# A change to a kernel

A Trainium2 kernel in Tile. Each change is traced through the code before it is run; then its result is given, and at the end why.

## The inputs

From the reference program:

~~~python
D_MODEL = 1024
BATCH = 1
SEQ = 256
DEPTH = 2
CHUNK = 64
MEM_LEN = 256
Q_BLOCK = 128
N_MIXERS = 2
DA_HEADS = 6
DA_HEAD_DIM = 64
DA_WIDTH = DA_HEADS * 2 * DA_HEAD_DIM
HG_HEADS = 6
HG_KEY_DIM = 128
HG_VAL_DIM = 128
HG_KEY_WIDTH = HG_HEADS * HG_KEY_DIM
HG_VAL_WIDTH = HG_HEADS * HG_VAL_DIM
MEM_HEADS = 4
MEM_HEAD_DIM = 64
MEM_WIDTH = MEM_HEADS * MEM_HEAD_DIM
MIX_WIDTH = DA_WIDTH + MEM_WIDTH
D_FF_DENSE = 2816
N_EXPERTS = 8
TOP_K = 2
D_FF_EXPERT = 3584
EPS = 1e-6
MASK_VALUE = -1e30
N_A = (DEPTH + 1) // 2
N_B = DEPTH // 2
F32 = jnp.float32
RET_HEADS = 4
RET_DK = 256
RET_DV = 512
RET_CHUNK = 128
MLA_HEADS = 8
MLA_NOPE = 128
MLA_ROPE = 64
MLA_V = 128
MLA_Q_RANK = 256
MLA_KV_RANK = 256
ATTN_Q_BLOCK = 128
MOBA_HEADS = 16
MOBA_DH = D_MODEL // MOBA_HEADS
MOBA_BLOCK = 256
MOBA_TOPK = 3
MOBA_Q_CHUNK = 32
ROPE_THETA = 10000.0
LN_EPS = 1e-5
RMS_EPS = 1e-6
NEG = -1e30
DN_ALPHA = (2.0 * DEPTH) ** 0.25
DN_BETA = (8.0 * DEPTH) ** -0.25
N_ODD = DEPTH // 2
def setup_inputs(seed=0):
    out = dict(first_inputs(seed))
    for name, value in second_inputs(seed + 1).items():
        if name != "x":
            out[name + "_2"] = value
    for name, value in third_inputs(seed + 2).items():
        if name != "x":
            out[name + "_3"] = value
    return out
def setup_inputs(seed=0):
    import zlib
    import numpy as np
    out = dict(_drawn_inputs(seed))
    spreads = {}
    factors = {'a_mem_norm': 8.0,
     'b_out_norm': 3.324,
     'b_mem_norm': 8.0,
     'q_norm_even_2': 8.0,
     'kv_norm_even_2': 8.0,
     'norm_post_3': 2.958,
     'mlstm_conv_b_3': 2.692}
    for name, (base, spread) in spreads.items():
        noise = np.random.default_rng([zlib.crc32(name.encode()), seed]).standard_normal(out[name].shape)
        drawn = base * np.exp(spread * noise) if base else spread * noise
        out[name] = __import__('jax').numpy.asarray(drawn.astype(out[name].dtype))
    for name, factor in factors.items():
        out[name] = (out[name] * factor).astype(out[name].dtype)
    return out
~~~

## The kernel

This version passes the check below. Parts that the changes do not touch are left out, as marked.

~~~python
import math
from contextlib import ExitStack
import numpy as np
import concourse.bass as bass
import concourse.tile as tile
from concourse import mybir
from concourse._compat import with_exitstack
F32 = mybir.dt.float32
FR = mybir.dt.float32r
BF = mybir.dt.bfloat16
I32 = mybir.dt.int32
U32 = mybir.dt.uint32
# ... lines 13 to 16 left out
MUL, ADD, SUB, MAX, MIN = ALU.mult, ALU.add, ALU.subtract, ALU.max, ALU.min
P = 128
S = 256
D = 1024
# ... lines 21 to 23 left out
def constants():
    i = np.arange(P)
    c = {}
    c["ident"] = f32(np.eye(P))
# ... lines 28 to 64 left out
class Kern:
    def __init__(self, ctx, tc, ins, cst, out):
# ... lines 67 to 69 left out
        self.V, self.A, self.G, self.T = nc.vector, nc.scalar, nc.gpsimd, nc.tensor
        self.n = 0
        mk = lambda name, bufs, **k: ctx.enter_context(tc.tile_pool(name=name, bufs=bufs, **k))
        self.cp = mk("cp", 1)
        self.xp = mk("xp", 1)
        self.wp = mk("wp", 1)
        self.kp = mk("kp", 1)
        self.sm = mk("sm", 4)
        self.tp = mk("tp", 1)
        self.ps = mk("ps", 1, space=bass.MemoryType.PSUM)
# ... lines 80 to 86 stand in the diff
        if not self.spreading:
            self.spreading = True
            for _ in range(min(n, len(self.later))):
                self.later.pop(0)()
            self.spreading = False
    def nm(self, s="t"):
        self.n += 1
        return f"{s}{self.n}"
    def small(self, n, dtype=F32, tag=None):
        return self.sm.tile([P, n], dtype, name=self.nm("s"), tag=tag or f"s{n}", bufs=6)
    def w2(self, shape=(P, 512), dtype=F32, tag="w2", bufs=None):
        return self.tp.tile(list(shape), dtype, name=self.nm("w"), tag=tag, bufs=bufs or self.NW)
    def bank(self, tag, shape=(P, 512), dtype=F32):
        return self.ps.tile(list(shape), dtype, name=self.nm("p"), tag="mm" if tag == "mm" else "q", bufs=4)
    def load(self, dst, src, eng=None):
        (eng or self.nc.sync).dma_start(dst, src)
    def const(self, name, pool=None, shape=None, dtype=F32):
        t = (pool or self.cp).tile(list(shape or self.c[name].shape), dtype, name=self.nm("c"))
        self.load(t, self.c[name])
        return t
    def bcast(self, src, n, pool, eng=None):
        t = pool.tile([P, n], F32, name=self.nm("b"))
        self.load(t, bass.AP(tensor=src.tensor, offset=src.offset, ap=[[0, P], [1, n]]), eng)
        return t
    def setup(self):
        self.ident = self.const("ident")
        self.gains = {}
        self.mem = self.load_mem()
    def load_mem(self):
        mem = self.big("kl", (P, 2, D))
        for m in range(2):
            self.load(mem[:, m], self.i["mem"][0, m * P:(m + 1) * P, :])
        return mem
    def columns(self, specs, pool=None):
# ... lines 121 to 130 left out
        for g in groups:
            tot = g[-1][3] + g[-1][2]
            r = self.w2((P, P))
            for key, ap, n, at in g:
                self.load(r[at:at + n, :], bass.AP(tensor=ap.tensor, offset=ap.offset, ap=[[P, n], [1, P]]))
            pt = self.bank("tp")
            self.T.transpose(pt[:, :tot], r[:tot, :], self.ident[:tot, :tot])
            t = pool.tile([P, tot], F32, name=self.nm("g"))
            self.V.tensor_copy(t, pt[:, :tot])
            for key, ap, n, at in g:
                self.gains[key] = t[:, at:at + n]
    def rsq(self, v, scale=1.0, eps=0.0, mk=None):
        V = self.V
        n = v.shape[1]
        h, y, t = (mk() if mk else self.small(n, tag=f"r{n}") for _ in range(3))
        V.tensor_scalar(y, v, float(scale), float(eps), op0=MUL, op1=ADD)
        V.tensor_scalar(h, y, -0.5, None, op0=MUL)
        V.tensor_scalar(y.bitcast(I32), y.bitcast(I32), 1, None, op0=ALU.arith_shift_right)
# ... lines 149 to 163 left out
    def ktile(self):
        a = self.kp.tile([P, 8, S], FR, name=self.nm("kh"), tag="kh", bufs=self.NK)
        b = self.kp.tile([P, 8, S], FR, name=self.nm("kl"), tag="kl", bufs=self.NK)
        return a, b
    def big(self, which, shape, dtype=F32):
        return self.kp.tile(list(shape), dtype, name=self.nm("big"), tag=which, bufs=self.NK)
    def to_k(self, src, nk, kt, k0=0, gain=None, bias=None, scale=1.0):
        hi, lo = kt
        step = 1 if gain is not None else 2
        for k in range(0, nk, step):
            kk = min(step, nk - k)
            pt = self.bank("tp")
            pv = pt.rearrange("p (k t) -> p k t", t=S)
            for j in range(kk):
                for m in range(2):
                    self.T.transpose(pv[:, j, m * P:(m + 1) * P], src[:, m, (k + j) * P:(k + j + 1) * P], self.ident)
            h, l = hi[:, k0 + k:k0 + k + kk], lo[:, k0 + k:k0 + k + kk]
            if bias is not None:
# ... lines 182 to 188 left out
            elif gain is not None:
# ... lines 190 to 192 left out
            elif scale != 1.0:
                self.A.activation(h, pv[:, :kk], AF.Copy, scale=scale)
                self.V.scalar_tensor_tensor(l, pv[:, :kk], scale, h.bitcast(F32), op0=MUL, op1=SUB)
            else:
                self.A.activation(h, pv[:, :kk], AF.Copy)
                self.V.tensor_tensor(l, pv[:, :kk], h.bitcast(F32), SUB)
    def slot(self):
        pool, n = self.added
        self.turn = (self.turn + 1) % (self.NRAW + n)
# ... lines 202 to 209 stand in the diff
            wi = ap.shape[1]
            self.load(rv[:, :, at:at + wi], ap.rearrange("(k p) c -> p k c", p=P))
# ... lines 212 to 217 stand in the diff
        lo = self.wp.tile([P, 2048], FR, name=self.nm("wlo"), tag="wlo", bufs=self.NLO)[:, :n]
        self.A.activation(hi, raw, AF.Copy)
        self.V.tensor_tensor(lo, raw, hi.bitcast(F32), SUB)
        self.spread(self.pace)
        return hi.rearrange("p (k c) -> p k c", k=nk), lo.rearrange("p (k c) -> p k c", k=nk)
    def linear(self, kts, nkt, parts, w, ms=((0, P), (P, P)), bias=None, k_first=0):
        out = [self.bank("mm") for _ in ms]
        step = max(1, min(nkt, 2048 // w))
        if bias is not None:
            for o, (a, n) in zip(out, ms):
                self.T.matmul(o[:n, :w], self.ones2[:, :n], bias, start=True, stop=False)
        for k0 in range(0, nkt, step):
            nk = min(step, nkt - k0)
            wh, wl = self.weights([ap[k0 * P:(k0 + nk) * P, :] for ap in parts], nk, w)
            for o, (a, n) in zip(out, ms):
                for k in range(nk):
                    kh, kl = kts[(k0 + k) // 8]
                    kk = (k0 + k) % 8
                    first, last = k0 + k == 0 and bias is None, k0 + k == nkt - 1
                    self.T.matmul(o[:n, :w], kh[:, kk, a:a + n], wh[:, k], start=first, stop=False)
                    self.T.matmul(o[:n, :w], kh[:, kk, a:a + n], wl[:, k], start=False, stop=False)
                    self.T.matmul(o[:n, :w], kl[:, kk, a:a + n], wh[:, k], start=False, stop=last)
        return out
    def linear_fm(self, kt, ap):
        wh, wl = self.weights([ap], 8, S)
        o = self.bank("mm", (P, 2, S))
        for b in range(2):
            sl = slice(b * P, (b + 1) * P)
            for k in range(8):
                self.T.matmul(o[:, b], wh[:, k, sl], kt[0][:, k], start=(k == 0), stop=False)
                self.T.matmul(o[:, b], wh[:, k, sl], kt[1][:, k], start=False, stop=False)
                self.T.matmul(o[:, b], wl[:, k, sl], kt[0][:, k], start=False, stop=(k == 7))
        return o
    def split_bias(self):
        b = self.w2((120, 124))
        hi = self.w2((120, 124), FR, tag="w1", bufs=2)
        self.load(b, self.i["b_in_3"][0].rearrange("(r c) -> r c", r=120))
        self.V.tensor_copy(hi, b)
        self.V.tensor_tensor(b, b, hi.bitcast(F32), SUB)
        dp = self.ctx.enter_context(self.tc.tile_pool(name="dp", bufs=1, space=bass.MemoryType.DRAM))
        self.brow = dp.tile([2, 14880], F32, name="brow")
        self.load(self.brow[0].rearrange("(r c) -> r c", r=120), hi.bitcast(F32))
        self.load(self.brow[1].rearrange("(r c) -> r c", r=120), b)
    def bias_rows(self, cols):
        r = self.p3.tile([2, 512], FR, name=self.nm("br"), tag="br", bufs=2)
        at = 0
        for c, w in cols:
            self.load(r[:, at:at + w].bitcast(F32), self.brow[:, c:c + w])
            at += w
        return r[:, :at]
    def residual(self, kts, nkt, W):
        for n in range(2):
            o = self.linear(kts, nkt, [W[:, n * 512:(n + 1) * 512]], 512)
            for m in range(2):
                xs = self.x[:, m, n * 512:(n + 1) * 512]
                self.V.tensor_tensor(xs, xs, o[m], ADD)
    def softmax_rows(self, s, G, p, sums):
        nb = self.small(G)
        self.V.tensor_reduce(nb, s, AX.X, MAX, negate=True)
        for g in range(G):
            self.A.activation(p[:, g], s[:, g], AF.Exp, bias=nb[:, g:g + 1], accum_out=sums[:, g:g + 1])
    def causal(self, m, heads, po, dv, sums):
        nk = P * (m + 1)
        G = 512 // nk
        T = self.T
        for h0 in range(0, len(heads), G):
            hs = heads[h0:h0 + G]
            n = len(hs)
            s = self.bank("at", (P, G, nk))
            for j, (qk, _) in enumerate(hs):
                for i, (q, k) in enumerate(qk):
                    T.matmul(s[:, j], q[:, m * P:(m + 1) * P], k[:, :nk], start=(i == 0), stop=False)
                T.matmul(s[:, j, m * P:], self.identb, self.causal_b, start=False, stop=True)
            p = self.w2((P, G, nk))
            self.softmax_rows(s[:, :n], n, p, sums[:, h0:h0 + n])
# ... lines 293 to 296 left out
    def mem_attention(self, kT, v, qT, cat, at):
        for m in range(2):
            o = self.bank("at")
            rr = self.small(4)
            for j in range(2):
                s = self.bank("at", (P, 2, S))
                sl = slice(64 * j, 64 * j + 64)
                for b in range(2):
                    self.T.matmul(s[:, b], qT[sl, b, m * P:(m + 1) * P], kT[sl, b, :], start=True, stop=True)
                p = self.w2((P, 2, S))
                sums = self.small(2)
                self.softmax_rows(s, 2, p, sums)
                self.V.reciprocal(rr[:, j:4:2], sums)
# ... lines 310 to 318 left out
    def transposed(self, blocks, eng=None, bufs=None, tag="w2"):
        pt = self.bank("tp", (P, 4, P))
        for j, b in enumerate(blocks):
            self.T.transpose(pt[:, j], b, self.ident)
# ... lines 323 to 329 left out
    def mem_side(self, pool, gain, W):
        mem = self.mem or self.load_mem()
        self.mem = None
        r = self.rsq(self.sumsq(mem, D), 1.0 / D, 1e-6)
        mk = self.ktile()
        self.to_k(mem, 8, mk, gain=self.gains[gain])
# ... lines 336 to 344 left out
    def fm(self, src, nb, dst, scale=None, offs=None):
        offs = offs or [b * P for b in range(nb)]
        for b0 in range(0, nb, 2):
# ... lines 348 to 350 left out
            for b in range(n):
                for m in range(2):
                    self.T.transpose(pv[:, b, m * P:(m + 1) * P], src[:, m, offs[b0 + b]:offs[b0 + b] + P], self.ident)
            if scale is None:
# ... lines 355 to 357 left out
    def block1_mix_a(self):
        I, V, A, T, tc = self.i, self.V, self.A, self.T, self.tc
        with tc.tile_pool(name=self.nm("pa"), bufs=1) as pool:
            W = I["a_w_in"][0]
            self.added = (pool, 1)
            kT_m, v_m = self.mem_side(pool, "a_mem_norm", I["a_w_mem_kv"][0])
            for m in range(2):
                self.load(self.x[:, m], I["x"][0, m * P:(m + 1) * P, :])
            dist = self.const("dist", pool)
            lv = pool.tile([P, 4, 64], F32, name="lamv")
            for j, n in enumerate(("a_lam_q1", "a_lam_k1", "a_lam_q2", "a_lam_k2")):
                ap = I[n]
                self.load(lv[:, j], bass.AP(tensor=ap.tensor, offset=ap.offset, ap=[[0, P], [1, 64]]))
# ... lines 371 to 380 left out
            xk = self.ktile()
            self.to_k(self.x, 8, xk, gain=self.gains["a_norm_mix"])
            rstd = self.rsq(self.sumsq(self.x, D), 1.0 / D, 1e-6)
            ck = self.ktile()
            rq = self.small(2)
            V.tensor_scalar(rq, rstd, 0.125, None, op0=MUL)
            o = self.linear([xk], 8, [W[:, 2304:2560]], 256)
# ... lines 388 to 395 left out
            for g in range(3):
# ... lines 397 to 400 left out
                for j in range(3):
                    c0 = 768 * j + S * g
                    o = self.linear([xk], 8, [W[:, c0:c0 + S]], S)
                    t = v if j == 2 else qk[j]
                    for m in range(2):
                        A.activation(t[:, m], o[m][:, :S], AF.Copy, scale=(rq if j == 0 else rstd)[:, m:m + 1])
# ... lines 407 to 409 left out
                for m in range(2):
                    nk = P * (m + 1)
                    sb = self.big("kh" if m == 0 else "kl", (P, 2, 2, S))
                    for j in range(2):
                        s = self.bank("at", (P, 2, S))
                        sl = slice(64 * j, 64 * j + 64)
                        for h in range(2):
                            T.matmul(s[:, h, :nk], qT[sl, h, m * P:(m + 1) * P], kT[sl, h, :nk], start=True, stop=True)
                        for h in range(2):
                            slope = 2.0 ** (-8.0 * (2 * g + h + 1) / 6)
                            V.scalar_tensor_tensor(sb[:, h, j, :nk], dist[:, m, :nk], -slope, s[:, h, :nk],
# ... lines 421 to 423 left out
                    nb, sums = self.small(4), self.small(4)
                    for h in range(2):
                        V.tensor_reduce(nb[:, 2 * h:2 * h + 2], sb[:, h, :, :nk], AX.X, MAX, negate=True)
                        for j in range(2):
                            A.activation(sb[:, h, j, :nk], sb[:, h, j, :nk], AF.Exp, bias=nb[:, 2 * h + j:2 * h + j + 1],
                                         accum_out=sums[:, 2 * h + j:2 * h + j + 1])
                    r = self.small(4)
                    V.reciprocal(r, sums)
                    V.tensor_copy(r0, r[:, 0:4:2])
                    aa = self.w2((P, 2, S))
                    for h in range(2):
                        cf = self.small(1)
                        V.scalar_tensor_tensor(cf, sums[:, 2 * h:2 * h + 1], neglam, r[:, 2 * h + 1:2 * h + 2],
                                               op0=MUL, op1=MUL)
                        V.scalar_tensor_tensor(aa[:, h, :nk], sb[:, h, 1, :nk], cf, sb[:, h, 0, :nk], op0=MUL, op1=ADD)
# ... lines 439 to 445 left out
            self.residual([ck], 8, I["a_w_out"][0])
            self.added = (None, 0)
    def head_rms(self, po, H, r0, gain, dst, gate=None):
        V, A = self.V, self.A
# ... lines 450 to 453 left out
        if r0 is not None:
# ... lines 455 to 457 left out
        if r0 is not None:
            V.tensor_tensor(f, f, r0, MUL)
        for h in range(H):
            V.scalar_tensor_tensor(dst[:, h * P:(h + 1) * P], po[:, h * P:(h + 1) * P], f[:, h:h + 1],
                                   gain if gate is None else gate[:, h * P:(h + 1) * P], op0=MUL, op1=MUL)
    def block1_dense(self):
        I, V, A = self.i, self.V, self.A
        W, Wd = I["dense_w_gate_up"][0], I["dense_w_down"][0]
        F = 2816
        xk = self.ktile()
        self.to_k(self.x, 8, xk, gain=self.gains["dense_norm"])
        rstd = self.rsq(self.sumsq(self.x, D), 1.0 / D, 1e-6)
        hk = [self.ktile() for _ in range(3)]
        self.swiglu([xk], W, F, rstd, hk, ((0, P), (P, P)))
        self.residual(hk, F // P, Wd)
    def swiglu(self, kts, W, F, rstd, hk, ms):
        V, A, T = self.V, self.A, self.T
        f = 0
        while f < F:
            w = min(512, F - f)
            nb = w // P
            go = self.linear(kts, 8, [W[:, f:f + w]], w, ms)
            uo = self.linear(kts, 8, [W[:, F + f:F + f + w]], w, ms)
            for m, (a, n) in enumerate(ms):
                sg = self.w2((P, 512))
                sc = 1.0 if rstd is None else rstd[:n, m:m + 1]
                A.activation(sg[:n, :w], go[m][:n, :w], AF.Silu, scale=sc)
                V.scalar_tensor_tensor(sg[:n, :w], uo[m][:n, :w], sc, sg[:n, :w], op0=MUL, op1=MUL)
                pt = self.bank("tp", (P, 4, P))
                for b in range(nb):
                    T.transpose(pt[:, b, :n], sg[:n, b * P:(b + 1) * P], self.ident[:n, :n])
                k0 = f // P
                b = 0
                while b < nb:
                    kt, kk = hk[(k0 + b) // 8], (k0 + b) % 8
                    e = min(nb - b, 8 - kk)
                    h, l = kt[0][:, kk:kk + e, a:a + n], kt[1][:, kk:kk + e, a:a + n]
                    A.activation(h, pt[:, b:b + e, :n], AF.Copy)
                    V.tensor_tensor(l, pt[:, b:b + e, :n], h.bitcast(F32), SUB)
                    b += e
            f += w
    def block1_mix_b(self):
        I, V, A, T, G, tc = self.i, self.V, self.A, self.T, self.G, self.tc
        with tc.tile_pool(name=self.nm("pb"), bufs=1) as pool:
            W = I["b_w_in"][0]
            stage = self.big("kh", (P, 2, 8, P))
            self.load(stage, self.c["levels"])
            levels = self.big("kl", (P, 2, 8, P), FR)
            V.tensor_copy(levels, stage)
            stage = self.big("kh", (P, 7 * 64 + P))
            self.load(stage, self.c["levsel"])
# ... lines 509 to 513 left out
            xk = self.ktile()
            self.to_k(self.x, 8, xk, gain=self.gains["b_norm_mix"])
            rstd = self.rsq(self.sumsq(self.x, D), 1.0 / D, 1e-6)
            rq = self.small(2)
            V.tensor_scalar(rq, rstd, 0.125, None, op0=MUL)
            ck = self.ktile()
            fz = self.big("kh", (P, 2, 768))
            kk = self.big("kl", (P, 2, 768))
            for n in range(2):
                o = self.linear([xk], 8, [W[:, 768 + 384 * n:768 + 384 * (n + 1)]], 384)
                for m in range(2):
                    sl = slice(384 * n, 384 * (n + 1))
                    z, k = fz[:, m, sl], kk[:, m, sl]
                    A.activation(z, o[m][:, :384], AF.Copy, scale=rstd[:, m:m + 1])
                    A.activation(k, z, AF.Abs)
                    A.activation(k, k, AF.Exp, scale=-1.0)
            o = self.linear([xk], 8, [W[:, 3072:3328]], S)
# ... lines 531 to 533 left out
            ln = self.big("kh", (P, 2, 768))
# ... lines 535 to 538 left out
            fh = self.big("kh", (P, 2, 768), FR)
# ... lines 540 to 547 left out
            for g in range(3):
# ... lines 549 to 552 left out
                o = self.linear([xk], 8, [W[:, c0:c0 + S], W[:, 1536 + c0:1536 + c0 + S]], 512)
                for m in range(2):
                    A.activation(q[:, m], o[m][:, :S], AF.Copy, scale=rstd[:, m:m + 1])
                    A.activation(v[:, m], o[m][:, S:], AF.Copy, scale=rstd[:, m:m + 1])
                o = self.linear([xk], 8, [W[:, 2304 + c0:2304 + c0 + S]], S)
                for m in range(2):
                    A.activation(gt[:, m], o[m][:, :S], AF.Copy, scale=rstd[:, m:m + 1])
# ... lines 560 to 570 left out
                for h in range(2):
                    at = pool.tile([P, 3, P], F32, name=self.nm("at"), tag="at", bufs=2)
                    ats.append(at)
                    V.memset(at, 0.0)
                    fs = slice(c0 + h * P, c0 + (h + 1) * P)
                    for half in range(2):
                        e = pool.tile([P, 2, 4, P], F32, name=self.nm("e"), tag="e", bufs=2)
                        for m in range(2):
                            d = self.bank("at", (P, 4, P))
                            for f in (fh, fl):
                                T.matmul(d, f[:, m, fs], levels[:, m, 4 * half:4 * half + 4], start=f is fh, stop=f is fl)
# ... lines 582 to 602 left out
                    for m in range(2):
                        ts = slice(m * P, (m + 1) * P)
# ... lines 605 to 609 left out
                for h, at in enumerate(ats):
                    hs = slice(h * P, (h + 1) * P)
# ... lines 612 to 617 left out
            self.residual([ck], 8, I["b_w_out"][0])
    def moe(self):
        I, V, A, T, G, tc = self.i, self.V, self.A, self.T, self.G, self.tc
        E, F = 8, 3584
        with tc.tile_pool(name=self.nm("pe"), bufs=1) as pool:
# ... lines 623 to 625 left out
            self.load(rt, I["moe_router"][0].rearrange("(k p) e -> p k e", p=P))
            gr = self.big("kl", (P, D))
            self.load(gr, bass.AP(tensor=I["moe_norm"].tensor, offset=I["moe_norm"].offset, ap=[[0, P], [1, D]]))
            gain = self.gains["moe_norm"]
            V.tensor_tensor(rt, rt, gain.unsqueeze(2).to_broadcast([P, 8, E]), MUL)
            lp = [self.bank("mm") for _ in range(2)]
            for k in range(0, 8, 2):
                pt = self.bank("tp", (P, 2, S))
                for j in range(2):
                    for m in range(2):
                        T.transpose(pt[:, j, m * P:(m + 1) * P], self.x[:, m, (k + j) * P:(k + j + 1) * P], self.ident)
# ... lines 637 to 641 left out
            rstd = self.rsq(self.sumsq(self.x, D), 1.0 / D, 1e-6)
            sel = pool.tile([P, 2, E], F32, name="sel")
            cmb = pool.tile([P, 2, E], F32, name="cmb")
            for m in range(2):
                lg, mx, fx = self.small(E), self.small(8), self.small(8)
                ix = self.small(8, U32, tag="ix")
                V.tensor_scalar(lg, lp[m][:, :E], rstd[:, m:m + 1], None, op0=MUL)
# ... lines 649 to 674 left out
            V.tensor_copy(mi, most)
            t = self.big("kh", (P, 2, D))
            th, tl = (pool.tile([P, 2, D], FR, name=self.nm("t")) for _ in range(2))
            for m in range(2):
                V.scalar_tensor_tensor(t[:, m], self.x[:, m], rstd[:, m:m + 1], gr, op0=MUL, op1=MUL)
                A.activation(th[:, m], t[:, m], AF.Copy)
# ... lines 681 to 690 stand in the diff
        V, A, T = self.V, self.A, self.T
        pool, th, tl, sel, cmb, rk, iota = self.moe_state
        def places():
            g = pool.tile([P, 2, 2, P], FR, name=self.nm("g"), tag="g", bufs=2)
            for m in range(2):
                for j in range(2):
                    V.tensor_scalar(g[:, m, j], iota[:, base:base + P], rk[:, m, e + j:e + j + 1], sel[:, m, e + j:e + j + 1],
# ... lines 698 to 708 left out
        def back(j):
            gf = out["g"].bitcast(F32)
            pt = self.bank("tp", (P, 4, P))
            for m in range(2):
                T.transpose(pt[:, m], gf[:, m, j], self.ident)
# ... lines 714 to 722 left out
    def expert_slots(self, base):
        I, V, A, T, G = self.i, self.V, self.A, self.T, self.G
        E, F = 8, 3584
        got = {}
        for f in self.gather(0, base, got):
            f()
        for e in range(E):
            j = e % 2
            if j == 0:
                cur, got = got, {}
            elif e < E - 1:
                self.later += self.gather(e + 1, base, got)
            self.pace = 1
            W, Wd = I["moe_w_gate_up"][0, e], I["moe_w_down"][0, e]
            xk = tuple(t[:, :, j * P:(j + 1) * P] for t in cur["x"])
            gT, w = cur["back", j]
            hk = [self.ktile() for _ in range(2)]
            halves = [(a[:, :, s:s + P], b[:, :, s:s + P]) for a, b in hk for s in (0, P)]
            self.swiglu([xk], W, F, None, halves, ((0, P),))
            for n in range(2):
                o = self.linear(halves, F // P, [Wd[:, n * 512:(n + 1) * 512]], 512, ((0, P),))[0]
                yh, yl = self.w2(dtype=FR), self.w2(dtype=FR)
                A.activation(yh, o, AF.Copy, scale=w)
                V.scalar_tensor_tensor(yl, o, w, yh.bitcast(F32), op0=MUL, op1=SUB)
                def scatter(m, n=n, yh=yh, yl=yl, gT=gT):
                    o = self.bank("tp")
                    T.matmul(o, gT[:, m], yh, start=True, stop=False)
                    T.matmul(o, gT[:, m], yl, start=False, stop=True)
                    xs = self.x[:, m, n * 512:(n + 1) * 512]
                    V.tensor_tensor(xs, xs, o, ADD)
                self.later += [lambda m=m, f=scatter: f(m) for m in range(2)]
            if e == E - 1:
                self.spread(len(self.later))
        self.pace = 0
    def angles(self):
        I, V, A = self.i, self.V, self.A
        self.cos = self.bp.tile([P, 2, 160], F32, name="cos")
        self.sin = self.bp.tile([P, 2, 160], F32, name="sin")
        inv = self.w2((P, 160))
        c = self.c["inv"]
        self.load(inv, bass.AP(tensor=c.tensor, offset=c.offset, ap=[[0, P], [1, 160]]))
        pi = self.small(2, I32, tag="posi")
        self.load(pi, I["positions_2"][0].rearrange("(m p) -> p m", p=P))
# ... lines 766 to 770 left out
        big = 12582912.0
# ... lines 772 to 775 left out
        V.tensor_scalar(k, a, 1.0 / two_pi, big, op0=MUL, op1=ADD)
        V.tensor_scalar(k, k, -big, None, op0=ADD)
# ... lines 778 to 786 left out
        V, G = self.V, self.G
# ... lines 788 to 797 left out
        self.A.activation(dst, o, AF.Copy, scale=scale)
        th = self.w2((P, n))
        self.A.activation(th, dst, AF.Tanh, scale=0.5)
        self.V.scalar_tensor_tensor(dst, th, 1.0, dst, op0=ADD, op1=MUL)
    def block2_even(self):
        I, V, A, T, G, tc = self.i, self.V, self.A, self.T, self.G, self.tc
        W = I["w_in_even_2"][0]
        fn = self.big("kl", (P, D))
        self.load(fn, bass.AP(tensor=I["final_norm"].tensor, offset=I["final_norm"].offset, ap=[[0, P], [1, D]]))
        with tc.tile_pool(name=self.nm("pv"), bufs=1) as pool:
            f4 = lambda *sh: pool.tile([P, *sh], F32, name=self.nm("f"), tag="f4", bufs=6)
            f2 = lambda *sh: pool.tile([P, *sh], F32, name=self.nm("f"), tag="f2", bufs=4)
            xk = self.ktile()
            self.to_k(self.x, 8, xk, gain=self.gains["final_norm"])
            rstd = pool.tile([P, 2], F32, name="rstd")
            V.tensor_copy(rstd, self.rsq(self.sumsq(self.x, D), 1.0 / D, 1e-6))
# ... lines 814 to 817 left out
            for m in range(2):
                A.activation(lat[:, m], o[m], AF.Copy, scale=rstd[:, m:m + 1])
            mg = self.big("kh", (P, 2, D))
# ... lines 821 to 823 left out
            for w in (384, 352, 352):
                o = self.linear([xk], 8, [W[:, at:at + w]], w)
                for m in range(2):
                    c = 64 if at == 6656 else 0
                    if c:
                        A.activation(kpe[:, m, 64:], o[m][:, :64], AF.Copy, scale=rstd[:, m:m + 1])
                    g0 = at + c - 6720
                    self.gate(o[m][:, c:w], mg[:, m, g0:g0 + w - c], rstd[:, m:m + 1])
# ... lines 832 to 841 left out
            self.to_k(lat, 2, lk, 0, gain=self.gains["q_norm"])
            self.to_k(lat[:, :, S:], 2, lk, 2, gain=self.gains["kv_norm"])
# ... lines 844 to 852 left out
            for hf in range(2):
# ... lines 854 to 859 left out
                kv = self.big("kl", (P, 2, D))
# ... lines 861 to 876 left out
                for m in range(2):
# ... lines 878 to 880 left out
                    sums, r = self.small(4), self.small(4)
                    self.causal(m, heads, po, P, sums)
                    V.reciprocal(r, sums)
                    V.tensor_scalar(r, r, 0.5, None, op0=MUL)
                    for h in range(4):
                        hs = slice(h * P, (h + 1) * P)
# ... lines 887 to 890 left out
            self.load(dec, self.c["decay"])
            rk = self.small(2, tag="rk")
            V.tensor_scalar(rk, rstd, 1.0 / 16, None, op0=MUL)
            ckr = [self.ktile() for _ in range(2)]
            for h in range(4):
                qk, v, gt = f4(2, 2, S), f4(2, 512), f4(2, 512)
                o = self.linear([xk], 8, [W[:, S * h:S * (h + 1)], W[:, 1024 + S * h:1024 + S * (h + 1)]], 512)
                for m in range(2):
                    A.activation(qk[:, m, 0], o[m][:, :S], AF.Copy, scale=rstd[:, m:m + 1])
# ... lines 900 to 911 left out
                o = self.linear([xk], 8, [W[:, 2048 + 512 * h:2048 + 512 * (h + 1)]], 512)
                for m in range(2):
                    A.activation(v[:, m], o[m], AF.Copy, scale=rstd[:, m:m + 1])
                o = self.linear([xk], 8, [W[:, 4096 + 512 * h:4096 + 512 * (h + 1)]], 512)
                for m in range(2):
                    self.gate(o[m], gt[:, m], rstd[:, m:m + 1])
# ... lines 918 to 926 left out
                for m in range(2):
# ... lines 928 to 935 left out
                    V.bn_aggr(mv, st)
                    f = self.rsq(mv[:, 1:2], 1.0, 1e-5)
                    nb = self.small(1)
                    V.tensor_scalar(f, f, 0.5, None, op0=MUL)
                    V.scalar_tensor_tensor(nb, mv[:, 0:1], -1.0, f, op0=MUL, op1=MUL)
                    A.activation(cat[:, m], po, AF.Identity, scale=f, bias=nb)
# ... lines 942 to 948 stand in the diff
            o = self.linear(kts, nkt, [W[:, n * 512:(n + 1) * 512]], 512)
            for m in range(2):
                xs = self.x[:, m, n * 512:(n + 1) * 512]
                self.V.scalar_tensor_tensor(xs, xs, alpha, o[m], op0=MUL, op1=ADD)
    def post_norm(self, i, split=True):
        I, V = self.i, self.V
        gb = self.big("kl", (P, 2, D))
        for j, n in enumerate(("ln_g_2", "ln_b_2")):
            ap = I[n][i]
            self.load(gb[:, j], bass.AP(tensor=ap.tensor, offset=ap.offset, ap=[[0, P], [1, D]]))
        for m in range(2):
            xm = self.x[:, m]
            st, mv = self.small(12), self.small(2)
            for j in range(2):
                V.bn_stats(st[:, 6 * j:6 * j + 6], xm[:, 512 * j:512 * (j + 1)])
            V.bn_aggr(mv, st)
            f = self.rsq(mv[:, 1:2], 1.0, 1e-5)
            V.scalar_tensor_tensor(xm, xm, mv[:, 0:1], gb[:, 0], op0=SUB, op1=MUL)
            V.scalar_tensor_tensor(xm, xm, f, gb[:, 1], op0=MUL, op1=ADD)
        if split:
            xk = self.ktile()
            self.to_k(self.x, 8, xk)
            return xk
    def block2_odd(self, xk):
        I, V, A, T, G, tc = self.i, self.V, self.A, self.T, self.G, self.tc
        W = I["w_in_odd_2"][0]
        with tc.tile_pool(name=self.nm("po"), bufs=1) as pool:
# ... lines 976 to 982 left out
            for g in range(2):
                rot = []
                for j in range(2):
                    t, r = f4(2, 512), f4(2, 512)
                    c0 = 1024 * j + 512 * g
                    o = self.linear([xk], 8, [W[:, c0:c0 + 512]], 512)
# ... lines 989 to 997 left out
                for b0 in range(0, 4, 2):
                    pt = self.bank("tp", (P, 2, S))
                    for b in range(2):
                        for m in range(2):
                            T.transpose(pt[:, b, m * P:(m + 1) * P], rot[0][:, m, (b0 + b) * P:(b0 + b + 1) * P], self.ident)
# ... lines 1003 to 1006 left out
                o = self.linear([xk], 8, [W[:, c0:c0 + 512]], 512)
                for m in range(2):
                    A.activation(v[:, m], o[m], AF.Copy)
                o = self.linear([xk], 8, [W[:, c0 + 1024:c0 + 1536]], 512)
# ... lines 1011 to 1013 left out
                for m in range(2):
# ... lines 1015 to 1017 left out
                    sums, r = self.small(8), self.small(8)
                    self.causal(m, heads, po, 64, sums)
                    V.reciprocal(r, sums)
                    V.tensor_scalar(r, r, 0.5, None, op0=MUL)
                    V.tensor_tensor(cat[:, m].rearrange("p (h e) -> p h e", h=8), po.rearrange("p (h e) -> p h e", h=8),
                                    r.unsqueeze(2).to_broadcast([P, 8, 64]), MUL)
# ... lines 1024 to 1030 stand in the diff
        self.V.tensor_copy(self.identb, self.ident)
        cz = self.w2((P, P))
        self.load(cz, self.c["causal"])
        self.causal_b = self.cp.tile([P, P], BF, name="causalb")
        self.V.tensor_copy(self.causal_b, cz)
        self.ones2 = self.cp.tile([2, P], FR, name="ones2")
        self.V.memset(self.ones2.bitcast(F32), 1.0)
        b = I["b_in_3"][0]
        W = I["mlstm_conv_w_3"][0]
        dw = I["conf_dw_w_3"][0]
        specs = [(n, I[n], 8) for n in ("b_norm_mix", "b_mem_norm", "dense_norm", "moe_norm", "final_norm")]
        specs += [("q_norm", I["q_norm_even_2"], 2), ("kv_norm", I["kv_norm_even_2"], 2),
                  ("c", I["c_3"], 8), ("b_ada", I["b_ada_3"], 24), ("norm_pre", I["norm_pre_3"], 8),
                  ("norm_post", I["norm_post_3"], 8), ("pe", I["nsa_cmp_pe_3"], 64),
                  ("b_a", b[0:2048], 16), ("b_b", b[5128:8200], 24), ("b_c", b[8200:9736], 12),
                  ("b_cks", b[9736:9992], 2), ("b_ckw", b[10248:10504], 2), ("cw_b", I["mlstm_conv_b_3"], 16),
                  ("cw", W, 64), ("dw_b", I["conf_dw_b_3"], 8), ("cln_g", I["conf_ln_g_3"], 8),
                  ("cln_b", I["conf_ln_b_3"], 8), ("dw0", dw[0:16], 128), ("dw1", dw[16:31], 120)]
# ... lines 1049 to 1062 stand in the diff
            A.activation(r[:1], o[:1], AF.Copy)
# ... lines 1064 to 1072 stand in the diff
        bias = self.bias_rows(cols)
        return self.linear([self.hk], 8, [I["w_in_3"][0][:, a:a + n] for a, n in cols], sum(n for _, n in cols), bias=bias)
    def branch(self, i, yk, mk=None):
        I, V, A, G = self.i, self.V, self.A, self.G
        for n in range(2):
            sl = slice(n * 512, (n + 1) * 512)
            o = self.tm(11808 + 1024 * i + 512 * n, 512)
# ... lines 1080 to 1082 left out
            o = self.linear([yk], 8, [I["w_branch_3"][0, i][:, sl]], 512)
            for m in range(2):
                if i == 0:
                    V.scalar_tensor_tensor(self.merged[:, m, sl], th[m], 1.0, o[m], op0=ADD, op1=MUL)
                else:
                    V.scalar_tensor_tensor(th[m], th[m], 1.0, o[m], op0=ADD, op1=MUL)
                    (V if mk else G).tensor_tensor(self.merged[:, m, sl], self.merged[:, m, sl], th[m], ADD)
            if mk:
# ... lines 1091 to 1096 stand in the diff
            A.activation(xn[:, m], self.x[:, m], AF.Square, accum_out=ss)
            rstd = self.rsq(ss, 1.0 / D, 1e-6)
# ... lines 1099 to 1104 stand in the diff
            yk = self.mlstm()
            self.merged = self.big("kl", (P, 2, D))
            self.branch(0, yk)
            state = self.nsa_in()
            self.pace = 0
            self.spread(len(self.later))
            yk2 = self.nsa(*state)
            self.pace = 1
            yk = self.conformer_out(u)
            self.pace = 2
            self.branch(1, yk)
            self.pace = 0
            self.spread(len(self.later))
            gnp = self.big("kh", (P, D))
            for n in range(2):
                b = self.w2((P, 4, P))
                A.activation(b, self.ada[:, 16 + 4 * n:20 + 4 * n].unsqueeze(2).to_broadcast([P, 4, P]), AF.Copy)
                pt = self.bank("tp", (P, 4, P))
                for j in range(4):
                    T.transpose(pt[:, j], b[:, j], self.ident)
# ... lines 1125 to 1135 left out
            for m in range(2):
                s1 = self.small(1)
                V.tensor_tensor(s1, ss[:, 2 * m:2 * m + 1], ss[:, 2 * m + 1:2 * m + 2], ADD)
                f = self.rsq(s1, 1.0 / D, 1e-6)
                t = self.big("kl", (P, D))
                for n in range(2):
                    sl = slice(n * 512, (n + 1) * 512)
                    V.scalar_tensor_tensor(t[:, sl], outs[n][m], f, gnp[:, sl], op0=MUL, op1=MUL)
                    V.tensor_tensor(t[:, sl], t[:, sl], self.x[:, m, sl], ADD)
                    self.load(self.out[0, m * P:(m + 1) * P, sl], t[:, sl])
    def mlstm(self):
        I, V, A, T, G, pool = self.i, self.V, self.A, self.T, self.G, self.p3
# ... lines 1148 to 1150 left out
        self.load(tri, self.c["tri"])
# ... lines 1152 to 1157 left out
        cw, cb = self.gains["cw"], self.gains["cw_b"]
        self.mlstm_weights(self.tm(5120, 8), tri, wt, em)
        for h in range(4):
# ... lines 1161 to 1163 left out
            self.load(nq, bass.AP(tensor=ap.tensor, offset=ap.offset, ap=[[0, P], [1, S]]))
# ... lines 1165 to 1177 left out
            for j in range(2):
                o = self.linear_fm(self.hk, I["w_in_3"][0][:, 1024 * j + S * h:1024 * j + S * (h + 1)])
                for b in range(2):
                    kb = 8 * j + 2 * h + b
                    A.activation(ci[:, 2 * j + b, 3:], o[:, b], AF.Identity, bias=self.gains["b_a"][:, kb:kb + 1])
# ... lines 1183 to 1192 left out
            for m in range(2):
                nk = P * (m + 1)
                s = self.bank("at")
                for b in range(2):
                    T.matmul(s[:, :nk], u[:, b, m * P:(m + 1) * P], u[:, 2 + b, :nk], start=(b == 0), stop=(b == 1))
# ... lines 1198 to 1223 left out
        V, A, T, pool = self.V, self.A, self.T, self.p3
# ... lines 1225 to 1229 left out
        A.activation(t, t, AF.Exp, scale=-1.0)
        A.activation(t, t, AF.Ln, bias=1.0)
        V.scalar_tensor_tensor(lf, lf, 0.0, t, op0=MIN, op1=SUB)
# ... lines 1233 to 1260 left out
        A.activation(em, em, AF.Exp, scale=-1.0)
# ... lines 1262 to 1265 left out
    def conformer_in(self):
        I, V, A, G, pool = self.i, self.V, self.A, self.G, self.p3
        W = I["w_in_3"][0]
# ... lines 1269 to 1293 left out
    def conformer_out(self, u):
        I, V, A, T = self.i, self.V, self.A, self.T
        W = I["w_in_3"][0]
# ... lines 1297 to 1332 left out
    def nsa_in(self):
        I, V, A, T, G, pool = self.i, self.V, self.A, self.T, self.G, self.p3
        W = I["w_in_3"][0]
# ... lines 1336 to 1390 left out
        qT = self.big("kh", (P, 8, S))
        for g in range(4):
            o = self.linear_fm(self.hk, W[:, 8200 + S * g:8200 + S * (g + 1)])
# ... lines 1394 to 1397 left out
        for c0, n in ((9736, "b_cks"), (10248, "b_ckw")):
            o = self.linear_fm(self.hk, W[:, c0:c0 + S])
            k = f2(2, S)
            for g in range(2):
                A.activation(k[:, g], o[:, g], AF.Identity, bias=self.gains[n][:, g:g + 1])
# ... lines 1403 to 1413 left out
    def nsa(self, kcmp, vcmp, qT, ks, v, ga):
        I, V, A, T, G, pool = self.i, self.V, self.A, self.T, self.G, self.p3
# ... lines 1416 to 1418 left out
        self.load(cmask, self.c["cmask"])
        yk = []
        def compressed(g, m, hc):
# ... lines 1422 to 1428 left out
            nb, sums, r = self.small(4), self.small(4), self.small(4)
# ... lines 1430 to 1433 left out
            V.tensor_reduce(sums, p, AX.X, ADD)
            V.tensor_scalar(r, sums, 1e-30, None, op0=MAX)
# ... lines 1436 to 1438 left out
            for h in range(4):
                T.transpose(pt[:16, h], p[:, h], self.ident)
# ... lines 1441 to 1447 left out
        def full(g, m, hc, w):
# ... lines 1449 to 1452 left out
            sums, r = self.small(4), self.small(4)
            self.causal(m, heads, po, P, sums)
            V.reciprocal(r, sums)
            V.tensor_tensor(r, r, gsl[:, :, 1 + w], MUL)
            for h in range(4):
                hs = slice(h * P, (h + 1) * P)
# ... lines 1459 to 1465 left out
        for g in range(2):
# ... lines 1467 to 1474 left out
            self.later.append(first)
            for m in range(2):
                self.later.append(lambda g=g, m=m, at=at: compressed(g, m, at["hc"]))
                for w in range(2):
                    self.later.append(lambda g=g, m=m, w=w, at=at: full(g, m, at["hc"], w))
            self.later.append(lambda g=g, at=at: gated(g, at["hc"], at["z"]))
        return yk
    def start(self):
        I = self.i
        self.columns([("a_mem_norm", I["a_mem_norm"], 8), ("a_norm_mix", I["a_norm_mix"], 8)])
    def finish(self):
        self.load(self.out[0].rearrange("(m p) d -> p m d", p=P), self.x)
    def run(self, phases=None):
        do = lambda p: phases is None or p in phases
        tc = self.tc
        self.start()
        with tc.tile_pool(name="bp", bufs=1) as self.bp:
            if do("a"):
                self.block1_mix_a()
            else:
                for m in range(2):
                    self.load(self.x[:, m], self.i["x"][0, m * P:(m + 1) * P, :])
            self.early()
            if do("d"):
                self.block1_dense()
            if do("b"):
                self.block1_mix_b()
# ... lines 1502 to 1509 stand in the diff
                if xk is None:
                    xk = self.ktile()
                    self.to_k(self.x, 8, xk)
                self.block2_odd(xk)
            if do("3"):
                self.block3()
        if not do("3"):
            self.finish()
_INS = ['x', 'mem', 'a_norm_mix', 'a_w_in', 'a_lam_q1', 'a_lam_k1', 'a_lam_q2', 'a_lam_k2', 'a_subln', 'a_mem_norm',
        'a_w_mem_kv', 'a_w_out', 'b_norm_mix', 'b_w_in', 'b_lb_logits', 'b_out_norm', 'b_mem_norm', 'b_w_mem_kv',
        'b_w_out', 'dense_norm', 'dense_w_gate_up', 'dense_w_down', 'moe_norm', 'moe_router', 'moe_w_gate_up',
        'moe_w_down', 'final_norm', 'positions_2', 'w_in_even_2', 'q_norm_even_2', 'w_uq_even_2',
        'kv_norm_even_2', 'w_ukv_even_2', 'w_out_even_2', 'w_in_odd_2', 'w_out_odd_2', 'ln_g_2', 'ln_b_2', 'c_3',
        'w_ada_3', 'b_ada_3', 'norm_pre_3', 'norm_post_3', 'w_in_3', 'b_in_3', 'mlstm_conv_w_3', 'mlstm_conv_b_3',
# ... lines 1524 to 1528 left out
def kernel(**inputs):
# ... lines 1530 to 1538 left out
    out = nc.dram_tensor("out_0_dram", (1, S, D), F32, kind="ExternalOutput").ap()
# ... lines 1540 to 1543 left out
~~~

## The check

Each version is built for the chip and then run in the instruction-level simulator with its race detector on. The run must end, and the outputs must be finite and agree with the reference within bounds. A version can fail by a data race, a semaphore race, a deadlock, NaN or inf, wrong values, a read of memory that it has not written, or a refusal by the build. The simulator fills memory that was never written with NaN and refuses most reads of bytes that still belong to an earlier tile. Tile gives a tile its slot at its first write; tiles of one tag take their slots in the order in which the code first writes them, while other ready work may be reordered; a deadlock over slots is found when the kernel is built. The race detector takes semaphore waits and drains, with what follows from them, as order. Queue order serves between TensorE's matmuls and transposes, except in the row-tile case below; on another engine it does not order a compute instruction's write after an earlier compute instruction's read, whatever the distance. It also counts as data races, when nothing orders them, two engines on one PSUM bank and 32-partition quadrant, reads included; two matmuls from different row tiles of one tiling mode into one bank and quadrant; and two Pool instructions in which different Q7 cores both read or both write the same 16 partitions, the cores being counted from each operand's start partition. A wait on an engine's compute instruction covers its earlier compute instructions. Most reads of SBUF or PSUM bytes last written under another tensor's name are refused, padding included.

## Change 1, to the kernel above

~~~diff
--- before.py
+++ after.py
@@ -80,7 +80,7 @@
         self.NRAW, self.NHI, self.NLO, self.NK, self.NW = 3, 3, 3, 4, 5
         self.XM = 1
         self.x = self.xp.tile([P, 2, D], F32, name="x")
-        self.added, self.turn = (None, 0), 0
+        self.added, self.turn, self.ahead = (None, 0), 0, []
         self.later, self.pace, self.spreading = [], 0, False
         self.setup()
     def spread(self, n):
@@ -202,8 +202,8 @@
         if self.turn < n:
             return pool.tile([P, 2048], F32, name=self.nm("raw"), tag="raw", bufs=n)
         return self.wp.tile([P, 2048], F32, name=self.nm("raw"), tag="raw", bufs=self.NRAW)
-    def plain(self, parts, nk, w):
-        raw = self.slot()
+    def plain(self, parts, nk, w, slot=None):
+        raw = slot if slot is not None else self.slot()
         rv = raw[:, :nk * w].rearrange("p (k c) -> p k c", k=nk)
         at = 0
         for ap in parts:
@@ -212,6 +212,8 @@
             at += wi
         return raw
     def weights(self, parts, nk, w):
+        if self.ahead:
+            return self.ahead.pop(0)
         n = nk * w
         raw = self.plain(parts, nk, w)[:, :n]
         hi = self.wp.tile([P, 2048], FR, name=self.nm("whi"), tag="whi", bufs=self.NHI)[:, :n]
@@ -681,10 +683,14 @@
                 V.tensor_tensor(tl[:, m], t[:, m], th[:, m].bitcast(F32), SUB)
             self.moe_state = (pool, th, tl, sel, cmb, rk, iota)
             self.added = (pool, self.XM)
-            self.adaptive()
+            self.adaptive((0, 1, 2), lambda: None)
+            W = I["moe_w_gate_up"][0, 0]
+            self.ahead = [self.weights([W[k * P:(k + 4) * P, :512]], 4, 512) for k in (0, 4)]
             n = self.nc.values_load(mi[0:1, 0:1], min_val=0, max_val=S)
+            kept, self.ahead = self.ahead, []
             with tc.If(n > P):
                 self.expert_slots(P)
+            self.ahead = kept
             self.expert_slots(0)
             self.added = (None, 0)
     def gather(self, e, base, out):
@@ -942,7 +948,9 @@
                     G.tensor_tensor(cat[:, m], cat[:, m], gt[:, m], MUL)
                 self.to_k(cat, 4, ckr[h // 2], 4 * (h % 2))
             self.deep_residual([ckr[0], ckr[1], ckc], 24, I["w_out_even_2"][0])
-        return self.post_norm(0)
+        xk = self.post_norm(0)
+        self.adaptive((3,), lambda: self.big("kh", (P, 2048)))
+        return xk
     def deep_residual(self, kts, nkt, W):
         alpha = 4.0 ** 0.25
         for n in range(2):
@@ -1024,7 +1032,7 @@
                     G.tensor_tensor(cat[:, m], cat[:, m], gt[:, m], MUL)
                 self.to_k(cat, 4, ck, 4 * g)
             self.deep_residual([ck], 8, I["w_out_odd_2"][0])
-        return self.post_norm(1, split=False)
+        self.post_norm(1, split=False)
     def early(self):
         I = self.i
         self.identb = self.cp.tile([P, P], BF, name="identb")
@@ -1049,14 +1057,15 @@
         self.columns(specs, self.bp)
         self.angles()
         self.split_bias()
-    def adaptive(self):
+    def adaptive(self, ns, slot):
         I, V, A, T = self.i, self.V, self.A, self.T
         c = self.gains["c"]
-        self.ada = self.bp.tile([P, 24], F32, name="ada")
-        for n in range(6):
+        if 0 in ns:
+            self.ada = self.bp.tile([P, 24], F32, name="ada")
+        for n in ns:
             o = self.bank("mm")
             for k0 in (0, 4):
-                w = self.plain([I["w_ada_3"][0][k0 * P:(k0 + 4) * P, n * 512:(n + 1) * 512]], 4, 512)
+                w = self.plain([I["w_ada_3"][0][k0 * P:(k0 + 4) * P, n * 512:(n + 1) * 512]], 4, 512, slot())
                 for k in range(4):
                     T.matmul(o[:1], c[:, k0 + k:k0 + k + 1], w[:, k * 512:(k + 1) * 512], start=(k0 + k == 0), stop=(k0 + k == 7))
             r = self.w2()
@@ -1064,9 +1073,13 @@
             pt = self.bank("tp")
             for j in range(4):
                 T.transpose(pt[:, j:j + 1], r[:1, j * P:(j + 1) * P], self.ident[:1, :1])
-            V.tensor_tensor(self.ada[:, 4 * n:4 * n + 4], pt[:, :4], self.gains["b_ada"][:, 4 * n:4 * n + 4], ADD)
-        V.scalar_tensor_tensor(self.ada[:, 8:16], self.ada[:, 8:16], 1.0, self.gains["norm_pre"], op0=ADD, op1=MUL)
-        V.tensor_tensor(self.ada[:, 16:24], self.ada[:, 16:24], self.gains["norm_post"], MUL)
+            sl = slice(4 * n, 4 * n + 4)
+            ad = self.ada[:, sl]
+            V.tensor_tensor(ad, pt[:, :4], self.gains["b_ada"][:, sl], ADD)
+            if n in (2, 3):
+                V.scalar_tensor_tensor(ad, ad, 1.0, self.gains["norm_pre"][:, 4 * n - 8:4 * n - 4], op0=ADD, op1=MUL)
+            elif n > 3:
+                V.tensor_tensor(ad, ad, self.gains["norm_post"][:, 4 * n - 16:4 * n - 12], MUL)
     def tm(self, c0, w, more=()):
         I = self.i
         cols = [(c0, w), *more]
@@ -1091,6 +1104,8 @@
                 self.to_k(self.merged[:, :, sl], 4, mk, 4 * n, scale=0.5)
     def block3(self):
         I, V, A, T, tc = self.i, self.V, self.A, self.T, self.tc
+        if not self.even:
+            self.adaptive((3,), lambda: None)
         xn = self.big("kh", (P, 2, D))
         for m in range(2):
             ss = self.small(1)
@@ -1099,6 +1114,8 @@
             A.activation(xn[:, m], self.x[:, m], AF.Copy, scale=rstd)
         self.hk = self.ktile()
         self.to_k(xn, 8, self.hk, gain=self.ada[:, 8:16], bias=self.ada[:, 0:8])
+        alt = ["kl", "kh"] * 2
+        self.adaptive((4, 5), lambda: self.big(alt.pop(), (P, 2048)))
         with tc.tile_pool(name=self.nm("p3"), bufs=1) as self.p3:
             u = self.conformer_in()
             self.pace = 6
@@ -1502,8 +1519,9 @@
             if do("m"):
                 self.moe()
             elif do("3"):
-                self.adaptive()
+                self.adaptive((0, 1, 2), lambda: None)
             xk = None
+            self.even = do("e")
             if do("e"):
                 xk = self.block2_even()
             if do("o"):
~~~

### Trace

1. Hunks in order.
 - `__init__`: adds the Python list `self.ahead`.
 - `plain`: gains an optional `slot` tile in place of `self.slot()`.
 - `weights`: returns a stored pair when `self.ahead` is not empty (tags `whi`, `wlo`).
 - `moe`: runs `adaptive` for n = 0..2 only, prepares two weight pairs before `values_load`, hides them during the `If`, and restores them for `expert_slots(0)`.
 - `block2_even`: stores `post_norm`'s result and runs n = 3 with two `kh` tiles.
 - `block2_odd`: drops its return value.
 - `adaptive`: takes `ns` and `slot`; the gain step now works on four columns per n.
 - `block3`: runs n = 3 if `self.even` is false, then n = 4, 5 through `kl` and `kh`.
 - `run`: new call arguments, and sets `self.even`.

2. Do the stored pairs match what the first two `weights` calls would have made? In `expert_slots(0)` the initial `gather(0, ...)` ends in closures whose printed parts call `transpose` and `tensor_scalar`; part of `gather` is left out. The first printed `linear` is in `swiglu`, with f = 0, w = min(512, 3584) = 512 and step = min(8, 2048 // 512) = 4. It asks for `ap[k0 * P:(k0 + nk) * P, :]` at k0 = 0 (rows 0..511) and k0 = 4 (rows 512..1023), columns 0..511. The prepared parts are `W[k * P:(k + 4) * P, :512]` for k = 0 and 4, with W = `I["moe_w_gate_up"][0, 0]`, which is expert 0 as in `expert_slots`. `pop(0)` gives k = 0, then k = 4. The third call, `uo`, finds an empty list and loads normally. Shapes are (P, 4, 512) either way.

3. Can the list be eaten while it is being built? The comprehension assigns `self.ahead` only when finished; both inner calls see the old empty list and do the real work. `kept, self.ahead = self.ahead, []` keeps `expert_slots(P)` from popping. Without that, the Python trace would have spent the pairs in the conditional branch.

4. A popped call skips `self.spread(self.pace)`. Is queued work lost? At e = 0 nothing is pending: `expert_slots(P)` ended with `self.spread(len(self.later))`, and additions for e = 0 come only after its `swiglu`, from the scatters. Two skipped spreads at pace 1 pop nothing from an empty list. While the pairs are prepared, the pace is still 0.

5. Do the two held pairs starve the `If`? NHI = NLO = 3 as printed in `__init__`. The pairs' last readers are matmuls in `expert_slots(0)`, after the `If`, so two `whi` and two `wlo` slots stay occupied throughout the branch. Inside it, `linear` takes one pair per k0, then issues that pair's matmuls before the next `weights` call.
 First trip: hi and lo go into the third slots, and the matmuls into `o` consume them. Second trip: the same slots must wait for those matmuls, which need only this pair, `kts` and an `mm` bank, all available earlier in the branch. Middle and last trips are alike, including `Wd` with F // P = 28 k tiles: seven weight groups in sequence. One free slot per tag therefore suffices, at the cost of overlap.

6. Does that hold if a slot were assigned by fixed rotation? Then the second `whi` in the branch would want a held slot, freed only after the `If`: a cycle. Tile, however, allocates from a pool of free slots rather than by turn, at first write; the freed third slot is the one handed out. `raw` is not held: it is released once the activation and the subtraction have read it, both ahead of the `If`. The `turn` counter selects only which pool supplies raw, and each pool's raw tile dies quickly.

7. Are the pairs still intact when read after the `If`? Their tiles keep their slots until the last access, and Tile tracks those accesses, so no branch tile can be placed over them whether or not the branch is taken.

8. `adaptive` arithmetic. n = 0, 1 write columns 0..7 with the bias only. n = 2 uses `norm_pre[:, 0:4]` on columns 8..11; n = 3 uses `[:, 4:8]` on 12..15; n = 4 uses `norm_post[:, 0:4]` on 16..19; n = 5 uses `[:, 4:8]` on 20..23. These equal the removed whole-range operations column by column. The in-place operations have exactly matching input and output, in fp32 SBUF on VectorE; the first add reads one operand from PSUM, which is within the Trainium skill's limit of one PSUM tensor input ("PSUM — Partial Sum Buffer").

9. Is `ada` written before it is read? The tile is created at `0 in ns`, in `bp`, which stays open through block3. Columns 0..11 come in `moe`, 12..15 in `block2_even`, all before `to_k(xn, ..., gain=self.ada[:, 8:16], bias=self.ada[:, 0:8])`. Columns 16..23 are written after that call and before `self.ada[:, 16 + 4 * n:20 + 4 * n]` near the end. `self.even` is set before `block2_even` and true in a full run, so block3's first conditional is skipped; n = 3 runs once.

10. The `kh` and `kl` staging. `big("kh", (P, 2048))` is 8192 bytes per partition, the same as a ktile half of 8 x 256 fp32, so the tag does not grow. After `post_norm(0)` the live `kh` tile needed later is xk's; two staging tiles follow among four slots, and each is released by its four matmuls. In block3, `alt.pop()` yields kh, kl, kh, kl: exactly four calls for n = 4, 5 and k0 = 0, 4, so the list is not overrun. The live tiles are `hk`'s pair and `xn`, which `to_k` finishes with. `plain` fills all 4 x 512 columns, so the matmuls read only written bytes, under the staging tile's own name and fp32 dtype.

11. PSUM and engines. Each n uses one `mm` bank and one `q` bank, four slots each. The accumulation over eight matmuls starts at k0 + k = 0 and stops at 7, within one bank; no second group shares it. Output `o[:1]` is one quadrant, evacuated by row 0 alone; the `pt` read covers the four transposed columns. Semaphores between TensorE, ScalarE and VectorE come from Tile's tracking.

12. Is the return value of `block2_odd` used? `self.block2_odd(xk)` discards it, and `post_norm(..., split=False)` returned None. In `block2_even`, `xk` is returned as before, still unreleased because `block2_odd` reads it later.

13. Weighing. Values, indices and lifetimes agree everywhere printed. The riskiest new access is holding two of three `whi`/`wlo` slots across the `If`; it is closed by `linear` consuming each pair before requesting the next, together with free-pool slots. Deadlock over those slots is the remaining danger, should slots be handled differently around the branch. The forecast is a pass.

Verdict before the run: it passes the check (chance of passing: 82 in 100).

### Result

The version deadlocked.

~~~text
DeadlockException: Deadlock detected!
Tile whi892_4981 (needed by I-4890, BassTileConditionalBlock from kernel.py::691) is waiting for a slot of tag 'whi' of pool 'wp' (bufs=3); only 2 of that tag's slots are held (by whi862_4866, whi865_4872), but this control-flow block can't start until as many are free as its body uses.
If the tiles on a line above must be live at the same time, raise bufs= for their tag or give some of them another tag.
  line 1558, in kernel: with tile.TileContext(nc) as tc:
~~~

## Trying a fix

The fault lies in trace step 5. Its one free slot is not enough: tag 'whi' has bufs=3, whi862_4866 and whi865_4872 hold two, and I-4890, the conditional block, needs whi892_4981 as well as every other slot its body uses free before it starts. The pairs are read only after it. 'wlo' is held alike. What crosses the branch must sit in a tag its body never uses.

~~~diff
--- before.py
+++ after.py
@@ -213,8 +213,6 @@
         return raw
     def weights(self, parts, nk, w):
-        if self.ahead:
-            return self.ahead.pop(0)
         n = nk * w
-        raw = self.plain(parts, nk, w)[:, :n]
+        raw = (self.ahead.pop(0) if self.ahead else self.plain(parts, nk, w))[:, :n]
         hi = self.wp.tile([P, 2048], FR, name=self.nm("whi"), tag="whi", bufs=self.NHI)[:, :n]
         lo = self.wp.tile([P, 2048], FR, name=self.nm("wlo"), tag="wlo", bufs=self.NLO)[:, :n]
@@ -686,10 +684,12 @@
             self.adaptive((0, 1, 2), lambda: None)
             W = I["moe_w_gate_up"][0, 0]
-            self.ahead = [self.weights([W[k * P:(k + 4) * P, :512]], 4, 512) for k in (0, 4)]
+            held = pool.tile([P, 2048], F32, name=self.nm("raw"), tag="raw", bufs=self.XM)
+            kept = [self.plain([W[:4 * P, :512]], 4, 512, held)]
             n = self.nc.values_load(mi[0:1, 0:1], min_val=0, max_val=S)
-            kept, self.ahead = self.ahead, []
+            self.added = (None, 0)
             with tc.If(n > P):
                 self.expert_slots(P)
             self.ahead = kept
+            self.added = (pool, self.XM)
             self.expert_slots(0)
             self.added = (None, 0)
~~~

Only one raw tile now crosses the branch, in the single 'raw' slot of the moe pool. With self.added at (None, 0) the body draws raw from 'wp' alone, so all its slots can be free. The first weights call afterwards splits the held rows 0 to 511; the second loads normally. No tag grows, so space is unchanged. The price is that one load, not two split pairs, is prepared early. A hidden fault in the staged adaptive calls remains the main risk. Chance of passing: 88 in 100.

The patched version passed the check.

The run confirms that the block can be placed with no `whi` or `wlo` tile held over it. It does not show that `self.added = (None, 0)` was needed by itself, and the patched version was not run on a chip. The try's sentence that what crosses the branch "must sit in a tag its body never uses" is too strict: a tag that the body uses would also serve if, beside the held tiles, it had as many slots free as the body uses, and the message itself offers a larger `bufs=` as one way. The patch cures the fault and leaves the branch body one raw slot less, since it no longer draws from the moe pool. It gives up the split ahead of the `If` and the early load of rows 512 to 1023. No other printed place carries tiles of `weights` or `plain` over an `If`.

## Why change 1 failed

The rule comes from the message: a control-flow block "can't start until as many are free as its body uses". Tile schedules an `If` as one discrete unit, so a slot whose last reader has to come after the block cannot come free for it. The body's exact demand is not printed; the refusal shows that it exceeds one. Before the change, `weights` was not called ahead of the `If` for use behind it, so the body could have all of both tags.

On a chip. The build stops while the instructions are being ordered, so no program exists and nothing reaches a chip.

The trace in hindsight. Step 5 went wrong: "One free slot per tag therefore suffices, at the cost of overlap." It ran the branch body as straight-line code, without checking what a conditional block needs before it starts. Step 6 repeated this by testing only rotation against a free pool, and step 13 rested the pass on both. The printed code gave the suspicious facts: `NHI` and `NLO` are 3, two pairs are made before `tc.If`, `kept` carries them past it, and the body calls `weights` many times. That instructions inside an `If` cannot interleave with those outside pointed to reserving for the whole block; that the slots must be free before the block starts is stated only by the message.

Step 7 was right that the pairs keep their slots until their last access, but read that only as protection. The patched version still carries a tile over the `If`, in a tag that the body leaves alone, and it passes. Step 4's claim that nothing is pending rests partly on `gather`, whose body is left out in part.

To carry over. When a change keeps tiles alive across a Tile `If`, count for each tag the slots left free against what the whole body uses at the block's start, not against what one trip of the body needs at a time.
